# A change to a kernel

A Trainium2 kernel in Tile. Each change is traced through the code before it is run; then its result is given, and at the end why.

## The inputs

From the reference program:

~~~python
D_MODEL = 1024
BATCH = 1
SEQ = 1024
DEPTH = 2
CHUNK = 64
EPS = 1e-6
GMLP_BLOCK = 128
A_HEADS = 4
A_WIDTH = D_MODEL // 2
A_HEAD_DIM = A_WIDTH // A_HEADS
POOL_WINDOWS = (2, 4, 8, 16)
B_GROUPS = len(POOL_WINDOWS)
B_WIDTH = D_MODEL // 2
B_GROUP_DIM = B_WIDTH // B_GROUPS
AB_IN_WIDTH = 2 * A_WIDTH + B_WIDTH
AB_OUT_WIDTH = A_WIDTH + B_WIDTH
RWKV_HEAD_DIM = 64
RWKV_HEADS = D_MODEL // RWKV_HEAD_DIM
DECAY_RANK = max(32, round(1.8 * D_MODEL ** 0.5 / 32) * 32)
AAA_RANK = max(32, round(1.8 * D_MODEL ** 0.5 / 32) * 32)
MV_RANK = max(32, round(1.3 * D_MODEL ** 0.5 / 32) * 32)
GATE_RANK = max(32, round(0.6 * D_MODEL ** 0.8 / 32) * 32)
GN_EPS = 64e-5
FFN_HIDDEN = ((8 * D_MODEL // 3 + 255) // 256) * 256
N_EVEN = (DEPTH + 1) // 2
N_ODD = DEPTH // 2
kernel_name = "hybrid_gmlp_pool_rwkv7_stream_encoder"
~~~

The reference program's inputs, by name, type and shape:

~~~text
x: float32 [1, 1024, 1024]
mix_norm: float32 [2, 1024]
ffn_norm: float32 [2, 1024]
final_norm: float32 [1024]
ab_w_in: float32 [1, 1024, 1536]
ab_w_out: float32 [1, 1024, 1024]
sgu_gain: float32 [1, 512]
sgu_w_s: float32 [1, 4, 128, 128]
sgu_bias: float32 [1, 4, 128]
pool_w: float32 [1, 4, 128, 128]
pool_scale: float32 [1, 512]
rwkv_mu: float32 [1, 6, 1024]
rwkv_w_r: float32 [1, 1024, 1024]
rwkv_w_k: float32 [1, 1024, 1024]
rwkv_w_v: float32 [1, 1024, 1024]
rwkv_w_o: float32 [1, 1024, 1024]
rwkv_w0: float32 [1, 1024]
rwkv_w1: float32 [1, 1024, 64]
rwkv_w2: float32 [1, 64, 1024]
rwkv_a0: float32 [1, 1024]
rwkv_a1: float32 [1, 1024, 64]
rwkv_a2: float32 [1, 64, 1024]
rwkv_g1: float32 [1, 1024, 160]
rwkv_g2: float32 [1, 160, 1024]
rwkv_k_k: float32 [1, 1024]
rwkv_k_a: float32 [1, 1024]
rwkv_r_k: float32 [1, 16, 64]
rwkv_ln_w: float32 [1, 1024]
rwkv_ln_b: float32 [1, 1024]
rwkv_v0: float32 [0, 1024]
rwkv_v1: float32 [0, 1024, 32]
rwkv_v2: float32 [0, 32, 1024]
ffn_w_gate: float32 [2, 1024, 2816]
ffn_w_up: float32 [2, 1024, 2816]
ffn_w_down: float32 [2, 2816, 1024]
~~~

## The kernel

This version passes the check below. Parts that the changes do not touch are left out, as marked.

~~~python
import math
from contextlib import ExitStack
import concourse.bass as bass
import concourse.tile as tile
from concourse import mybir
from concourse.masks import make_identity
from concourse._compat import with_exitstack
F32 = mybir.dt.float32
F32R = mybir.dt.float32r
AF = mybir.ActivationFunctionType
ALU = mybir.AluOpType
PSUM = bass.MemoryType.PSUM
DRAM = bass.MemoryType.DRAM
P = 128
D = 1024
T = 1024
KT = D // P
HT = 512
NF = 2816 // P
EPS = 1e-6
GN_EPS = 64e-5
DEC = math.exp(-0.5)
WINS = (2, 4, 8, 16)
STOP = None
RATIO = 1.2
@with_exitstack
def tile_trunk(
    ctx: ExitStack,
    tc: tile.TileContext,
# ... lines 30 to 33 left out
):
    nc = tc.nc
    act, dve, pool, pe, sp = nc.scalar, nc.vector, nc.gpsimd, nc.tensor, nc.sync
    x = x.flatten_outer_dims()
    out = out.flatten_outer_dims()
    def open_pool(**kw):
        es = ExitStack()
        return es.enter_context(tc.tile_pool(reuse_waits="tile", **kw)), es
    def bc(ap, shape):
        return ap.to_broadcast(shape)
    const = ctx.enter_context(tc.tile_pool(name="const", bufs=1, side="left"))
    wst = ctx.enter_context(tc.tile_pool(name="wst", bufs=3, side="left"))
    dram = ctx.enter_context(tc.tile_pool(name="dram", bufs=1, space=DRAM))
    ident = const.tile([P, P], F32, name="ident")
    make_identity(nc, ident)
    ones = const.tile([P, P], F32, name="ones")
    pool.memset(ones, 1.0)
    onesd = const.tile([P, 1], F32, name="onesd")
    pool.memset(onesd, 1.0 / D)
    mhalf = const.tile([P, 16], F32, name="mhalf")
    pool.memset(mhalf, -0.5)
    C_MIX, C_FFN, C_MU, C_W0, C_A0, C_KK, C_KA, C_RK, C_LNB = 0, 16, 32, 80, 88, 96, 104, 112, 120
    vec = const.tile([P, P], F32, name="vec")
    vec2 = const.tile([P, 8], F32, name="vec2")
    omv = const.tile([P, P], F32, name="omv")
    hfv = const.tile([P, 16], F32, name="hfv")
    def col(c):
        return vec[:, c : c + 1]
    plan, raws, ready, pos = [], {}, {}, [0]
    def push(key, parts, view=lambda t: t, dest=None):
        plan.append((key, parts, view, dest))
    def load_at(i):
        if i >= len(plan) or i in raws:
            return
        raw = wst.tile([P, D], F32, tag="raw", name="raw")
        for dst, src in plan[i][1]:
            act.dma_start(dst(raw), src)
        raws[i] = raw
    def whl():
        return wst.tile([P, D], F32R, tag="whi", name="whi"), wst.tile([P, D], F32R, tag="wlo", name="wlo")
    def split_at(i):
        if i >= len(plan) or i in ready:
            return
        load_at(i)
        key, _, view, dest = plan[i]
        raw = raws[i]
        if dest == "raw":
            ready[i] = raw
            return
        to = (dest or whl)()
        if to is None:
            return
        hi, lo = to
        split(view(raw), view(hi), view(lo))
        ready[i] = hi, lo
    def take(key):
        i = pos[0]
        assert plan[i][0] == key, (plan[i][0], key)
        pos[0] += 1
        split_at(i)
        load_at(i + 1)
        load_at(i + 2)
        if plan[i][3] != "raw":
            split_at(i + 1)
        return ready.pop(i)
    def split(src, hi, lo, eng=None):
        act.activation(hi, src, AF.Copy)
        (eng or dve).tensor_tensor(out=lo, in0=src, in1=hi.bitcast(F32), op=ALU.subtract)
    def colblk(w, m, n=P):
        return [(
            lambda raw: raw.rearrange("p (k m) -> p k m", m=P)[:, :, :n],
            w[:, m : m + n].rearrange("(k p) m -> p k m", p=P),
        )]
    def rowblk(w, r0, n=P):
        return [(lambda raw: raw[:n], w[r0 : r0 + n, :])]
    def kpair(w, kp, c0):
        return [(
            lambda raw: raw.rearrange("p (k m) -> p k m", k=2),
            w[kp * 256 : (kp + 1) * 256, c0 : c0 + 512].rearrange("(k p) m -> p k m", p=P),
        )]
    def v3(t):
        return t.rearrange("p (k m) -> p k m", m=P)
    w_in, w_out_ = ab_w_in[0], ab_w_out[0]
    ORD_Z = [11, 10, 9, 8]
    for h in range(2):
        for kp in range(4):
            push(("v0", h, kp), kpair(w_in, kp, 512))
    for m in ORD_Z + [0, 1, 2, 3]:
        push(("in", m), colblk(w_in, m * P))
    for m in range(8):
        push(("out", m), colblk(w_out_, m * P))
    GROUPS = [list(range(a, min(a + 3, 18))) for a in range(0, 18, 3)] + [[18, 19], [20, 21]]
    def ffn_events():
        for gi, g in enumerate(GROUPS):
            for f in g:
                if gi == 0 or f != g[0]:
                    yield "g", f
                yield "u", f
            if gi + 1 < len(GROUPS):
                yield "g", GROUPS[gi + 1][0]
            yield "d", g
    dests = {}
    def push_ffn(l, h):
        for kind, f in ffn_events():
            if kind == "g":
                push(("g", l, h, f), colblk(ffn_w_gate[l], f * P))
            elif kind == "u":
                push(("u", l, h, f), colblk(ffn_w_up[l], f * P))
            else:
                for ff in f:
                    push(("d", l, h, ff), rowblk(ffn_w_down[l], ff * P), dest=lambda: dests["d"]())
    def push_proj(h):
        push(("wa1", h), [
            (lambda raw: v3(raw)[:, :, 0:64], rwkv_w1[0].rearrange("(k p) m -> p k m", p=P)),
            (lambda raw: v3(raw)[:, :, 64:128], rwkv_a1[0].rearrange("(k p) m -> p k m", p=P)),
        ], dest="raw")
        push(("wa2", h), [(lambda raw: raw[0:64], rwkv_w2[0]), (lambda raw: raw[64:128], rwkv_a2[0])],
             dest=lambda: dests["wa2"]())
        push(("g1", h), colblk(rwkv_g1[0], 0))
        push(("g1b", h), colblk(rwkv_g1[0], 128, 32), lambda t: v3(t)[:, :, :32])
        push(("g2", h), rowblk(rwkv_g2[0], 0))
        push(("g2b", h), rowblk(rwkv_g2[0], 128, 32), lambda t: t[:32])
        for m in range(8):
            push(("k", h, m), colblk(rwkv_w_k[0], m * P))
            push(("r", h, m), colblk(rwkv_w_r[0], m * P))
        for cb in range(2):
            for kp in range(4):
                push(("v", h, cb, kp), kpair(rwkv_w_v[0], kp, cb * 512))
    def push_o(h):
        for i in range(4):
            push(("y", h, i), [(lambda raw: raw.rearrange("p (k t) -> p k t", k=2), y_d[h][:, 2 * i : 2 * i + 2, :])],
                 dest=lambda i=i, h=h: dests[("y", h)](i) if ("y", h) in dests else None)
        for m in range(8):
            push(("o", h, m), colblk(rwkv_w_o[0], m * P))
    y_d = [dram.tile([P, KT, HT], F32, name=f"y_d{h}") for h in range(2)]
    push_ffn(0, 0)
    push_proj(0)
    push_ffn(0, 1)
    push_proj(1)
    push_o(0)
    push_ffn(1, 0)
    push_o(1)
    push_ffn(1, 1)
    nt = ctx.enter_context(tc.tile_pool(name="nt", bufs=1, side="left"))
    ha_pool, ha_es = open_pool(name="ha", bufs=1, side="left")
    hb_pool, hb_es = open_pool(name="hb", bufs=1, side="left")
    hB = hb_pool.tile([P, KT, HT], F32, name="hB")
    hA = ha_pool.tile([P, KT, HT], F32, name="hA")
    H = [hA, hB]
    h_d = [dram.tile([P, KT, HT], F32, name=f"h_d{h}") for h in range(2)]
    psum = {}
    def open_psum(name, tags):
        es = ExitStack()
        pl = es.enter_context(tc.tile_pool(name=name, bufs=1, space=PSUM, reuse_waits="tile"))
        psum["pool"], psum["tags"] = pl, tags
        return es
    def pst(tag):
        t, n = psum["tags"][tag]
        return psum["pool"].tile([P, HT], F32, tag=t, bufs=n, name=t)
    def mmt():
        return pst("mm")
    def auxt():
        return pst("aux")
    DENSE = {"mm": ("mm", 5), "aux": ("aux", 3)}
    MIXED = {"mm": ("mm", 3), "aux": ("sm", 3), "sm": ("sm", 3)}
    PROJ = {"mm": ("mm", 3), "aux": ("aux", 4), "bo": ("bo", 1)}
    ps_es = open_psum("psd0", DENSE)
    def hsl(h):
        return slice(h * HT, (h + 1) * HT)
    def mm3(o, whi, wlo, xhi, xlo, first, last):
        pe.matmul(o, whi, xhi, start=first, stop=False)
        pe.matmul(o, whi, xlo, start=False, stop=False)
        pe.matmul(o, wlo, xhi, start=False, stop=last)
    def rsqrt(t):
        pool.tensor_tensor(out=t, in0=t, in1=mhalf[:, : t.shape[1]], op=ALU.pow)
    def norm_scale(h):
        acc = nt.tile([P, HT], F32, tag="nacc", bufs=1, name="nacc")
        act.activation(acc, H[h][:, 0, :], AF.Square)
        for k in range(1, KT):
            sq = nt.tile([P, HT], F32, tag="nsq", bufs=2, name="nsq")
            act.activation(sq, H[h][:, k, :], AF.Square)
            dve.tensor_tensor(out=acc, in0=acc, in1=sq, op=ALU.add)
        st = auxt()
        for j in range(4):
            pe.matmul(st[:, j : j + 1], acc[:, j * P : (j + 1) * P], onesd, start=True, stop=True)
        rs = nt.tile([P, 4], F32, tag="nrs", bufs=1, name="nrs")
        dve.tensor_scalar(out=rs, in0=st[:, 0:4], scalar1=EPS, scalar2=None, op0=ALU.add)
        rsqrt(rs)
        dg = nt.tile([P, 4, P], F32, tag="nsq", bufs=2, name="ndg")
        dve.tensor_tensor(
            out=dg, in0=bc(ident.unsqueeze(1), [P, 4, P]), in1=bc(rs.unsqueeze(2), [P, 4, P]), op=ALU.mult
        )
        b = auxt()
        pe.matmul(b, ones, dg.rearrange("p a b -> p (a b)"), start=True, stop=True)
        return b
    def norm_split(h, c0, pool_):
        b = norm_scale(h)
        hi = pool_.tile([P, KT, HT], F32R, tag="ahi", name="ahi")
        lo = pool_.tile([P, KT, HT], F32R, tag="alo", name="alo")
        for k in range(KT):
            hn = nt.tile([P, HT], F32, tag="nsq", bufs=2, name="hn")
            dve.scalar_tensor_tensor(
                out=hn, in0=H[h][:, k, :], scalar=col(c0 + k), in1=b, op0=ALU.mult, op1=ALU.mult
            )
            act.activation(hi[:, k, :], hn, AF.Copy)
            dve.tensor_tensor(out=lo[:, k, :], in0=hn, in1=hi[:, k, :].bitcast(F32), op=ALU.subtract)
        return hi, lo
    def dense(o, whi, wlo, xhi, xlo):
        wh, wl = v3(whi), v3(wlo)
        for k in range(KT):
            mm3(o, wh[:, k, :], wl[:, k, :], xhi[:, k, :], xlo[:, k, :], k == 0, k == KT - 1)
    def residual(m, h, o):
        dve.tensor_tensor(out=H[h][:, m, :], in0=H[h][:, m, :], in1=o, op=ALU.add)
    for tt in range(8):
        xt = wst.tile([P, D], F32, tag="raw", name="xt")
        sp.dma_start(xt, x[tt * P : (tt + 1) * P, :])
        for q in range(2):
            o = auxt()
# ... lines 252 to 254 left out
            dst = H[tt // 4][:, q * 4 : q * 4 + 4, (tt % 4) * P : (tt % 4 + 1) * P]
            src = o.rearrange("p (a b) -> p a b", b=P)
            if q == 0:
                dve.tensor_copy(dst, src)
            else:
                act.activation(dst, src, AF.Copy)
        if tt == 0:
            vrow = wst.tile([P, D], F32, tag="raw", name="vrow")
            vl = vrow[:, :P]
            def ld(c, src, n):
                act.dma_start(vl[c : c + n], src)
            ld(C_MIX, mix_norm.rearrange("l (k p) -> (l k) p", p=P), 16)
            ld(C_FFN, ffn_norm.rearrange("l (k p) -> (l k) p", p=P), 16)
            ld(C_MU, rwkv_mu[0].rearrange("l (k p) -> (l k) p", p=P), 48)
            ld(C_W0, rwkv_w0[0].rearrange("(k p) -> k p", p=P), 8)
# ... lines 270 to 286 left out
    actp, actp_es = open_pool(name="act0", bufs=2, side="right")
    l0, l0_es = open_pool(name="l0", bufs=1, side="right")
    wsT = l0.tile([P, 4, P], F32, name="wsT")
    pw = l0.tile([P, 4, P], F32, name="pw")
    bsb = l0.tile([P, 4, P], F32, name="bsb")
    ws = wst.tile([P, D], F32, tag="raw", name="ws")
# ... lines 293 to 300 left out
    tcnt = l0.tile([P, 16], F32, name="tcnt")
# ... lines 302 to 304 left out
    hn = [norm_split(h, C_MIX, actp) for h in range(2)]
    vt = [l0.tile([P, HT], F32, tag="vz", bufs=8, name="vt") for _ in range(8)]
    vss = l0.tile([P, 8], F32, name="vss")
    for h in range(2):
# ... lines 309 to 320 left out
        for j in range(4):
            act.activation(vt[h * 4 + j], ops[j], AF.Gelu)
            sq = nt.tile([P, HT], F32, tag="nsq", bufs=2, name="vsq")
# ... lines 324 to 330 left out
    mx = l0.tile([P, 4, T], F32, name="mx")
# ... lines 332 to 345 left out
    for m in ORD_Z:
# ... lines 347 to 350 left out
        for h in range(2):
            zq = l0.tile([P, HT], F32, tag="vz", bufs=8, name="zq")
# ... lines 353 to 355 left out
            zp = l0.tile([P, 16 + HT], F32, tag="zp", bufs=3, name="zp")
# ... lines 357 to 363 left out
            while w < win:
                n = l0.tile([P, 16 + HT], F32, tag="zw", bufs=2, name="zw")
# ... lines 366 to 374 left out
            dve.scalar_tensor_tensor(
                out=zq, in0=s[:, 16:], scalar=1.0 / win, in1=zp[:, 16:], op0=ALU.mult, op1=ALU.subtract,
            )
            o2 = auxt()
            pe.matmul(o2, pw[:, g, :], zq, start=True, stop=True)
            act.activation(zq, o2, AF.Copy, scale=vec2[:, 4 + g : 5 + g])
    for m in range(4):
        whi, wlo = take(("in", m))
        for h in range(2):
            o = mmt()
            dense(o, whi, wlo, *hn[h])
            u = l0.tile([P, HT], F32, tag="u", bufs=2, name="u")
            act.activation(u, o, AF.Gelu)
            dve.tensor_tensor(out=mx[:, m, hsl(h)], in0=mx[:, m, hsl(h)], in1=u, op=ALU.mult)
    ys = []
    for h in range(2):
        hi = actp.tile([P, KT, HT], F32R, tag="ahi", name="yhi")
        lo = actp.tile([P, KT, HT], F32R, tag="alo", name="ylo")
        ys.append((hi, lo))
        for k in (4, 5, 6, 7, 0, 1, 2, 3):
            src = zt[k - 4, h] if k >= 4 else mx[:, k, hsl(h)]
            act.activation(hi[:, k, :], src, AF.Copy)
            dve.tensor_tensor(out=lo[:, k, :], in0=src, in1=hi[:, k, :].bitcast(F32), op=ALU.subtract)
    KORD = (4, 5, 6, 7, 0, 1, 2, 3)
    def out_block(w, xs, h, m, kord):
        wh, wl = v3(w[0]), v3(w[1])
        o = mmt()
        for i, k in enumerate(kord):
            mm3(o, wh[:, k, :], wl[:, k, :], xs[0][:, k, :], xs[1][:, k, :], i == 0, i == KT - 1)
        residual(m, h, o)
    order = [(m, h) for m in range(6) for h in range(2)] + [(6, 0), (7, 0), (6, 1), (7, 1)]
    wo = {}
    for m, h in order:
        if m not in wo:
            wo[m] = take(("out", m))
        out_block(wo[m], ys[h], h, m, KORD)
    l0_es.close()
    actp_es.close()
    def dump(h):
        for j in range(4):
            tt = h * 4 + j
            for q in range(2):
                o = auxt()
                for jj in range(4):
                    pe.transpose(o[:, jj * P : (jj + 1) * P], H[h][:, q * 4 + jj, j * P : (j + 1) * P], ident)
                ot = wst.tile([P, D], F32, tag="raw", name="ot")
                dve.tensor_copy(ot[:, :512], o)
                sp.dma_start(out[tt * P : (tt + 1) * P, q * 512 : (q + 1) * 512], ot[:, :512])
    def fin_all():
        for e in pools[::-1]:
            e.close()
    pools = [ha_es, hb_es, ps_es]
    if STOP == "mix0":
        dump(0)
        dump(1)
        return fin_all()
    def ffn(l, h, actp, fp):
        hn = norm_split(h, C_FFN + 8 * l, actp)
        dests["d"] = lambda: (fp.tile([P, D], F32R, tag="wdhi", bufs=3, name="wdhi"),
                              fp.tile([P, D], F32R, tag="wdlo", bufs=3, name="wdlo"))
        yield
        sg, hid = {}, {}
        for kind, f in ffn_events():
            if kind == "g":
                wg = take(("g", l, h, f))
                o = mmt()
                dense(o, *wg, *hn)
                sg[f] = fp.tile([P, HT], F32, tag="sg", bufs=2, name="sg")
                act.activation(sg[f], o, AF.Silu)
                yield
            elif kind == "u":
                wu = take(("u", l, h, f))
                o = mmt()
                dense(o, *wu, *hn)
                s = sg.pop(f)
                dve.tensor_tensor(out=s, in0=s, in1=o, op=ALU.mult)
                hi = fp.tile([P, HT], F32R, tag="hidhi", bufs=3, name="hidhi")
                lo = fp.tile([P, HT], F32R, tag="hidlo", bufs=3, name="hidlo")
                act.activation(hi, s, AF.Copy)
                dve.tensor_tensor(out=lo, in0=s, in1=hi.bitcast(F32), op=ALU.subtract)
                hid[f] = (hi, lo)
                yield
            else:
                wd = {}
                for ff in f:
                    wd[ff] = take(("d", l, h, ff))
                for m in range(KT):
                    o = mmt()
                    ms = slice(m * P, (m + 1) * P)
                    for i, ff in enumerate(f):
                        mm3(o, wd[ff][0][:, ms], wd[ff][1][:, ms], *hid[ff], i == 0, i == len(f) - 1)
                    residual(m, h, o)
                    yield
    def drive(dense_gen, side_gen=None, ratio=1.0):
        due = 0.0
        for _ in dense_gen:
            due += ratio
            while side_gen is not None and due >= 1.0:
                due -= 1.0
                if next(side_gen, "end") == "end":
                    side_gen = None
        if side_gen is not None:
            for _ in side_gen:
                pass
    def open_ffn(name):
        a, aes = open_pool(name="act" + name, bufs=1, side="right")
        f, fes = open_pool(name="ffn" + name, bufs=1, side="right")
        return a, f, (fes, aes)
    NCH = T // 64
    ar_d = [dram.tile([8, P, 8, 2, 64], F32, name=f"ar_d{h}") for h in range(2)]
    bk_d = [dram.tile([8, P, 8, 2, 64], F32, name=f"bk_d{h}") for h in range(2)]
    v_d = [dram.tile([HT, D], F32, name=f"v_d{h}") for h in range(2)]
    g_d = [dram.tile([P, KT, HT], F32, name=f"g_d{h}") for h in range(2)]
    x1_d = [dram.tile([8, 2, 32, 8, 32], F32, name=f"x1_d{h}") for h in range(2)]
    xt_d = [dram.tile([8, 2, 2, 32, 8, 32], F32, name=f"xt_d{h}") for h in range(2)]
    at_d = [dram.tile([8, P, HT], F32, name=f"at_d{h}") for h in range(2)]
    pct = const.tile([P, NCH, 8], F32, name="pct")
    bon = const.tile([P, 8, 16], F32, name="bon")
    hlast = const.tile([P, KT, 1], F32, name="hlast")
    def c64(t):
        return t.rearrange("p (c t) -> p c t", t=64)
    def dense2(o, whi, wlo, xs, n=P):
        wh, wl = v3(whi), v3(wlo)
        for k in range(KT):
            mm3(o, wh[:, k, :n], wl[:, k, :n], xs[k][0], xs[k][1], k == 0, k == KT - 1)
    def sigm(dst, th):
        pool.tensor_scalar(out=dst, in0=th, scalar1=0.5, scalar2=0.5, op0=ALU.mult, op1=ALU.add)
    def project(h, last_h_pool):
        np_, np_es = open_pool(name=f"np{h}", bufs=1, side="right")
        hn1 = np_.tile([P, KT, 1 + HT], F32, name="hn1")
        if h == 0:
            pool.memset(hn1[:, :, 0:1], 0.0)
        else:
            pool.tensor_copy(hn1[:, :, 0:1], hlast)
        b = norm_scale(h)
# ... lines 510 to 512 left out
            )
        if h == 0:
            pool.tensor_copy(hlast, hn1[:, :, HT : HT + 1])
        sp.dma_start(h_d[h], H[h])
        last_h_pool.close()
        ep, ep_es = open_pool(name=f"ep{h}", bufs=1, side="right")
        rp, rp_es = open_pool(name=f"rp{h}", bufs=1, side="right")
        def tmp(tag, bufs=1, shape=None, dt=F32):
            return ep.tile(shape or [P, HT], dt, tag=tag, bufs=bufs, name=tag)
        def xpair():
            return (rp.tile([P, HT + 2], F32R, tag="xhi", bufs=16, name="xhi"),
                    rp.tile([P, HT + 2], F32R, tag="xlo", bufs=16, name="xlo"))
        w2 = tmp("w2hi", 1, [P, D], F32R), tmp("w2lo", 1, [P, D], F32R)
        w2hi, w2lo = w2
        dests["wa2"] = lambda: w2
        raw = take(("wa1", h))
        wsc = [tmp(tg, 1, [P, D]) for tg in ("xi", "xti")]
        r4, s4 = v3(raw), [v3(w) for w in wsc]
        for w, vv in zip(s4, (omv, vec)):
            for j, i in enumerate((1, 4)):
                m = vv[:, C_MU + 8 * i : C_MU + 8 * i + 8]
                sl = slice(j * 64, j * 64 + 64)
                pool.tensor_tensor(out=w[:, :, sl], in0=r4[:, :, sl], in1=bc(m.unsqueeze(2), [P, 8, 64]), op=ALU.mult)
        wcur, wprv = whl(), whl()
        split(wsc[0], *wcur)
        split(wsc[1], *wprv)
        o = mmt()
        n = 0
        for k in range(KT):
            xh, xl = xpair()
            split(hn1[:, k, :], xh[:, : 1 + HT], xl[:, : 1 + HT], pool if k % 2 else dve)
            for (wh, wl), c0 in ((wcur, 1), (wprv, 0)):
                sl = slice(c0, c0 + HT)
                mm3(o, v3(wh)[:, k, :], v3(wl)[:, k, :], xh[:, sl], xl[:, sl], n == 0, n == 15)
                n += 1
        twhi, twlo = tmp("twhi", 1, dt=F32R), tmp("twlo", 1, dt=F32R)
        t = tmp("kkn", 2)
        act.activation(t[0:64], o[0:64], AF.Tanh)
        act.activation(t[64:128], o[64:128], AF.Copy)
        split(t, twhi, twlo)
        def mix(i):
            res = []
# ... lines 555 to 621 left out
        def bonus(p, kt):
            for j in range(4):
                pe.matmul(
                    bo[:, j * 16 + 2 * p : j * 16 + 2 * p + 2], kt[:, j * P : (j + 1) * P], ind2, start=True, stop=True
                )
        def late(p, ar, bk, kt):
            interact(p, ar, bk)
            bonus(p, kt)
            if p % 4 == 3:
                invert(h, p - 3, iats[0], tmp)
        for p in range(KT):
# ... lines 633 to 687 left out
            dve.tensor_tensor(out=bk[:, :, 0, :], in0=c64(kkn), in1=c64(em), op=ALU.mult)
            sp.dma_start(bk_d[h][:, 0:64, p].rearrange("c q s j -> q c s j"), bk[0:64])
            sp.dma_start(bk_d[h][:, 64:128, p, 0].rearrange("c q j -> q c j"), bk[64:128, :, 1])
            sp.dma_start(bk_d[h][:, 64:128, p, 1].rearrange("c q j -> q c j"), bk[64:128, :, 0])
            dve.tensor_tensor(out=ar[:, :, 1, :], in0=c64(o), in1=c64(epx), op=ALU.mult)
            dve.scalar_tensor_tensor(out=kt, in0=o, scalar=col(C_RK + p), in1=kt, op0=ALU.mult, op1=ALU.mult)
            sp.dma_start(ar_d[h][:, :, p].rearrange("c q s j -> q c s j"), ar)
            prev = (p, ar, bk, kt)
        late(*prev)
        dve.tensor_copy(bon[:, h * 4 : h * 4 + 4, :], bo[:, 0:64].rearrange("p (a b) -> p a b", b=16))
        xs = mix(3)
        for cb in range(2):
            os_ = [(mmt, auxt)[(j + 2 * cb) // 2 % 2]() for j in range(4)]
            for kp in range(4):
                whi, wlo = take(("v", h, cb, kp))
                whi, wlo = (w.rearrange("p (k m) -> p k m", k=2) for w in (whi, wlo))
                for kk in range(2):
# ... lines 705 to 710 left out
            for j in range(4):
                t = tmp("mixt", 2)
                act.activation(t, os_[j], AF.Copy)
                sp.dma_start(v_d[h][j * P : (j + 1) * P, cb * 512 : (cb + 1) * 512], t)
        rp_es.close()
        ep_es.close()
        np_es.close()
    def invert(h, p0, iat, tmp):
        xi = tmp("xi", 1, [P, 32, 32])
        xf = xi.rearrange("p i c -> p (i c)")
        pool.memset(xf, 0.0)
        pool.memset(xf[:, 0:1024:33], 1.0)
        for j in range(31):
            n = 31 - j
            t = tmp("it", 1, [P, 256])[:, : n * (j + 1)].rearrange("p (i c) -> p i c", c=j + 1)
            sh = [P, n, j + 1]
            dve.tensor_tensor(
                out=t, in0=bc(iat[:, j, j + 1 : 32].unsqueeze(2), sh), in1=bc(xi[:, j, 0 : j + 1].unsqueeze(1), sh),
                op=ALU.mult,
            )
            xs = xi[:, j + 1 : 32, 0 : j + 1]
            dve.tensor_tensor(out=xs, in0=xs, in1=t, op=ALU.add)
        xti = tmp("xti", 1, [P, 32, 32])
        dve.tensor_copy(xti, xi.rearrange("p i c -> p c i"))
        for pj in range(4):
            for r in range(2):
                for q in range(2):
                    b0 = ((pj * 2 + r) * 2 + q) * 8
                    if q == 0:
                        sp.dma_start(x1_d[h][:, r, :, p0 + pj, :], xi[b0 : b0 + 8])
                    sp.dma_start(xt_d[h][:, r, q, :, p0 + pj, :], xti[b0 : b0 + 8])
    rows = [slice(0, 64), slice(64, 128)]
    W = {}
    def b8(t):
        return bc(t.unsqueeze(1), [P, 8, 64])
    gm = const.tile([P, P], F32, name="gm")
    pool.memset(gm, 1.0)
    for b in range(2):
        for c0, cmp in ((0, ALU.is_gt), (64, ALU.is_ge)):
            v = gm[rows[b], c0 : c0 + 64]
            pool.affine_select(
                out=v, in_=v, pattern=[[1, 64]], compare_op=cmp, fill=0.0, base=0, channel_multiplier=-1
            )
    state_d = const.tile([P, 8, 64], F32, name="state_d")
    pool.memset(state_d, 0.0)
    yps = {}
    def recur(h, wp):
        def wt(tag, bufs, shape):
            return wp.tile(shape, F32, tag=tag, bufs=bufs, name=tag)
        def smt():
            return pst("sm").rearrange("p (a b) -> p a b", b=64)
# ... lines 762 to 764 left out
        S = [state_d]
        def prod(lhs, rhs):
            o = smt()
            for p in range(8):
                for r in range(2):
                    pe.matmul(o[rows[r], p, :], lhs(r, p), rhs(r, p), start=True, stop=True)
            return o
        def prep(c):
# ... lines 773 to 780 left out
            XT = wt("XT", 2, [P, 8, 64])
# ... lines 782 to 843 left out
        def chain(c):
# ... lines 845 to 847 left out
            Q = wt("Q", 1, [P, 8, 64])
# ... lines 849 to 868 left out
            if c % 2 == 0:
                ypair[0] = psum["pool"].tile([P, 2, 8, 64], F32, tag="y", bufs=1, name="yp")
# ... lines 871 to 879 left out
        def post(jj):
            yp = ypair[0]
            j = h * 4 + jj
            gch = wt("gch", 1, [P, 8, P])
            sp.dma_start(gch, g_d[h][:, :, jj * P : (jj + 1) * P])
            vch = wt("vch", 1, [P, 8, 2, 64])
            sp.dma_start(vch, v_d[h][jj * P : (jj + 1) * P, :].rearrange("t (p r d) -> t p r d", r=2, d=64))
            st = wt("st", 1, [P, 2, 8, 6])
            for r in range(2):
                for p in range(8):
                    dve.bn_stats(out=st[:, r, p, :], in_=yp[:, r, p, :])
            sts = st.rearrange("p a b s -> p (a b) s")
            mean, dm, var = (wt(n, 1, [P, 16]) for n in ("mean", "dm", "var"))
            me, mo, ve, vo = (sts[:, :, i] for i in (1, 4, 2, 5))
            dve.tensor_tensor(out=mean, in0=me, in1=mo, op=ALU.add)
            dve.tensor_tensor(out=dm, in0=me, in1=mo, op=ALU.subtract)
            dve.tensor_tensor(out=var, in0=ve, in1=vo, op=ALU.add)
            dve.scalar_tensor_tensor(out=dm, in0=dm, scalar=16.0, in1=dm, op0=ALU.mult, op1=ALU.mult)
            dve.tensor_tensor(out=var, in0=var, in1=dm, op=ALU.add)
            dve.tensor_scalar(out=var, in0=var, scalar1=1.0 / 64, scalar2=GN_EPS, op0=ALU.mult, op1=ALU.add)
            rsqrt(var)
            dve.scalar_tensor_tensor(out=mean, in0=mean, scalar=-0.5, in1=var, op0=ALU.mult, op1=ALU.mult)
            yield
            ysb = wt("ysb", 1, [P, 8, 2, 64])
            for r in range(2):
                for p in range(8):
                    i = r * 8 + p
                    act.activation(
                        ysb[:, p, r, :], yp[:, r, p, :], AF.Identity, scale=var[:, i : i + 1], bias=mean[:, i : i + 1]
                    )
            yield
            yf, vf = (t.rearrange("t p r d -> t (p r d)") for t in (ysb, vch))
            pool.tensor_tensor(out=yf, in0=yf, in1=lnw, op=ALU.mult)
            v16 = vch.rearrange("t p r d -> t (p r) d")
            pool.tensor_tensor(out=v16, in0=v16, in1=bc(bon[:, j, :].unsqueeze(2), [P, 16, 64]), op=ALU.mult)
            pool.tensor_tensor(out=yf, in0=yf, in1=vf, op=ALU.add)
            yield
            for q in range(2):
                o = pst("sm").rearrange("p (a b) -> p a b", b=P)
                for i in range(4):
                    pe.transpose(o[:, i, :], yf[:, (q * 4 + i) * P : (q * 4 + i + 1) * P], ident)
                for i in range(4):
                    m = q * 4 + i
                    dve.scalar_tensor_tensor(
                        out=gch[:, m, :], in0=o[:, i, :], scalar=col(C_LNB + m), in1=gch[:, m, :],
                        op0=ALU.add, op1=ALU.mult,
                    )
                yield
            sp.dma_start(y_d[h][:, :, jj * P : (jj + 1) * P], gch)
        yield from prep(0)
        for c in range(8):
            yield from chain(c)
            if c < 7:
                yield from prep(c + 1)
            if c % 2 == 1:
                yield from post(c // 2)
    sp.dma_start(h_d[1], H[1])
    hb_es.close()
    pools.remove(hb_es)
    a, f, es = open_ffn("0a")
    drive(ffn(0, 0, a, f))
    for e in es:
        e.close()
    ps_es.close()
    ps_es = open_psum("psp0", PROJ)
    project(0, ha_es)
    pools.remove(ha_es)
    ps_es.close()
    ps_es = open_psum("psm0", MIXED)
    hb_pool, hb_es = open_pool(name="hb", bufs=1, side="left")
    H[1] = hb_pool.tile([P, KT, HT], F32, name="hB")
    sp.dma_start(H[1], h_d[1])
    wp, wp_es = open_pool(name="wp0", bufs=1, side="left")
    a, f, es = open_ffn("0b")
    drive(ffn(0, 1, a, f), recur(0, wp), RATIO)
    for e in es:
        e.close()
    wp_es.close()
    ps_es.close()
    ps_es = open_psum("psp1", PROJ)
    project(1, hb_es)
    ps_es.close()
    def out_proj(h, actp):
        hi = actp.tile([P, KT, HT], F32R, tag="ahi", name="yhi")
        lo = actp.tile([P, KT, HT], F32R, tag="alo", name="ylo")
        dests["y", h] = lambda i: [t[:, 2 * i : 2 * i + 2, :].rearrange("p k t -> p (k t)") for t in (hi, lo)]
        for i in range(4):
            take(("y", h, i))
        yield
        for m in range(KT):
            out_block(take(("o", h, m)), (hi, lo), h, m, range(KT))
            yield
    def final(h):
        for j in range(4):
            tt = h * 4 + j
            os_ = []
            ss = nt.tile([P, 2], F32, tag="fss", bufs=2, name="fss")
            for q in range(2):
                o = auxt()
                os_.append(o)
                for jj in range(4):
                    pe.transpose(o[:, jj * P : (jj + 1) * P], H[h][:, q * 4 + jj, j * P : (j + 1) * P], ident)
                sq = nt.tile([P, HT], F32, tag="nsq", bufs=2, name="fsq")
                act.activation(sq, o, AF.Square, accum_out=ss[:, q : q + 1])
            dve.tensor_tensor(out=ss[:, 0:1], in0=ss[:, 0:1], in1=ss[:, 1:2], op=ALU.add)
            dve.tensor_scalar(
                out=ss[:, 0:1], in0=ss[:, 0:1], scalar1=1.0 / D, scalar2=EPS, op0=ALU.mult, op1=ALU.add
            )
            rsqrt(ss[:, 0:1])
            ot = wst.tile([P, D], F32, tag="raw", name="ot")
            for q in range(2):
                cs = slice(q * 512, (q + 1) * 512)
                dve.scalar_tensor_tensor(
                    out=ot[:, cs], in0=os_[q], scalar=ss[:, 0:1], in1=fgb[:, cs], op0=ALU.mult, op1=ALU.mult
                )
            sp.dma_start(out[tt * P : (tt + 1) * P, :], ot)
    def layer1(h, a, f, hp):
        H[h] = hp.tile([P, KT, HT], F32, tag="h", name="h1")
        sp.dma_start(H[h], h_d[h])
        yield from out_proj(h, a)
        if STOP == "mix1":
            dump(h)
        yield from ffn(1, h, a, f)
    ps_es = open_psum("psm1", MIXED)
    wp, wp_es = open_pool(name="wp1", bufs=1, side="left")
    a, f, es = open_ffn("1")
    hp, hp_es = open_pool(name="h1a", bufs=1, side="right")
    drive(layer1(0, a, f, hp), recur(1, wp), RATIO)
    wp_es.close()
    ps_es.close()
    ps_es = open_psum("psd2", DENSE)
    hp2, hp2_es = open_pool(name="h1b", bufs=1, side="left")
    fgb_pool, fgb_es = open_pool(name="fgb", bufs=1, side="left")
    fgb = fgb_pool.tile([P, D], F32, name="fgb")
    act.dma_start(fgb, final_norm.partition_broadcast(P))
    end = {"mix1": lambda h: None, "ffn1": dump}.get(STOP, final)
    end(0)
    drive(layer1(1, a, f, hp2))
    end(1)
    fgb_es.close()
    hp2_es.close()
    hp_es.close()
    for e in es:
        e.close()
    ps_es.close()
_INS = [
    "x", "mix_norm", "ffn_norm", "final_norm", "ab_w_in", "ab_w_out", "sgu_gain", "sgu_w_s", "sgu_bias",
    "pool_w", "pool_scale", "rwkv_mu", "rwkv_w_r", "rwkv_w_k", "rwkv_w_v", "rwkv_w_o", "rwkv_w0", "rwkv_w1",
# ... lines 1028 to 1030 left out
_OUTS = [((1, 1024, 1024), "float32")]
def kernel(**inputs):
    import numpy as _np
    import concourse.bacc as _bacc
    import concourse.tile as _tile
    from concourse import mybir as _mybir
    from concourse.bass_utils import run_bass_kernel_spmd as _run
    nc = _bacc.Bacc("TRN2", target_bir_lowering=False, num_devices=1)
    arrays, args = {}, []
    for name in _INS:
        a = _np.ascontiguousarray(inputs[name])
        arrays[f"in_{name}_dram"] = a
        args.append(nc.dram_tensor(f"in_{name}_dram", a.shape, _mybir.dt.from_np(a.dtype), kind="ExternalInput").ap())
    for i, (shape, dtype) in enumerate(_OUTS):
        dt = _mybir.dt.from_np(_np.dtype(dtype))
        args.append(nc.dram_tensor(f"out_{i}_dram", shape, dt, kind="ExternalOutput").ap())
    with _tile.TileContext(nc) as tc:
# ... lines 1048 to 1051 left out
~~~

## The check

Each version is built for the chip and then run in the instruction-level simulator with its race detector on. The run must end, and the outputs must be finite and agree with the reference within bounds. A version can fail by a data race, a semaphore race, a deadlock, NaN or inf, wrong values, a read of memory that it has not written, or a refusal by the build. The simulator fills memory that was never written with NaN and refuses most reads of bytes that still belong to an earlier tile. Tile gives a tile its slot at its first write; tiles of one tag take their slots in the order in which the code first writes them, while other ready work may be reordered; a deadlock over slots is found when the kernel is built. The race detector takes semaphore waits and drains, with what follows from them, as order. Queue order serves between TensorE's matmuls and transposes, except in the row-tile case below; on another engine it does not order a compute instruction's write after an earlier compute instruction's read, whatever the distance. It also counts as data races, when nothing orders them, two engines on one PSUM bank and 32-partition quadrant, reads included; two matmuls from different row tiles of one tiling mode into one bank and quadrant; and two Pool instructions in which different Q7 cores both read or both write the same 16 partitions, the cores being counted from each operand's start partition. A wait on an engine's compute instruction covers its earlier compute instructions. Most reads of SBUF or PSUM bytes last written under another tensor's name are refused, padding included.

## Change 1, to the kernel above

~~~diff
--- before.py
+++ after.py
@@ -23,6 +23,8 @@
 WINS = (2, 4, 8, 16)
 STOP = None
 RATIO = 1.2
+N0B = 1
+N1A = 6
 @with_exitstack
 def tile_trunk(
     ctx: ExitStack,
@@ -60,10 +62,11 @@
     def col(c):
         return vec[:, c : c + 1]
     plan, raws, ready, pos = [], {}, {}, [0]
+    acts, dests = set(), {}
     def push(key, parts, view=lambda t: t, dest=None):
         plan.append((key, parts, view, dest))
     def load_at(i):
-        if i >= len(plan) or i in raws:
+        if i >= len(plan) or i in raws or (plan[i][0][0] in acts and plan[i][0][0] not in dests):
             return
         raw = wst.tile([P, D], F32, tag="raw", name="raw")
         for dst, src in plan[i][1]:
@@ -75,15 +78,14 @@
         if i >= len(plan) or i in ready:
             return
         load_at(i)
+        if i not in raws:
+            return
         key, _, view, dest = plan[i]
         raw = raws[i]
         if dest == "raw":
             ready[i] = raw
             return
-        to = (dest or whl)()
-        if to is None:
-            return
-        hi, lo = to
+        hi, lo = (dest or whl)()
         split(view(raw), view(hi), view(lo))
         ready[i] = hi, lo
     def take(key):
@@ -92,7 +94,8 @@
         pos[0] += 1
         split_at(i)
         load_at(i + 1)
-        load_at(i + 2)
+        if i + 1 in raws:
+            load_at(i + 2)
         if plan[i][3] != "raw":
             split_at(i + 1)
         return ready.pop(i)
@@ -120,21 +123,21 @@
             push(("v0", h, kp), kpair(w_in, kp, 512))
     for m in ORD_Z + [0, 1, 2, 3]:
         push(("in", m), colblk(w_in, m * P))
-    for m in range(8):
-        push(("out", m), colblk(w_out_, m * P))
+    for hf in range(2):
+        for m in range(8):
+            push(("out", hf, m), colblk(w_out_, m * P))
     GROUPS = [list(range(a, min(a + 3, 18))) for a in range(0, 18, 3)] + [[18, 19], [20, 21]]
-    def ffn_events():
-        for gi, g in enumerate(GROUPS):
+    def ffn_events(groups):
+        for gi, g in enumerate(groups):
             for f in g:
                 if gi == 0 or f != g[0]:
                     yield "g", f
                 yield "u", f
-            if gi + 1 < len(GROUPS):
-                yield "g", GROUPS[gi + 1][0]
+            if gi + 1 < len(groups):
+                yield "g", groups[gi + 1][0]
             yield "d", g
-    dests = {}
-    def push_ffn(l, h):
-        for kind, f in ffn_events():
+    def push_ffn(l, h, groups=GROUPS):
+        for kind, f in ffn_events(groups):
             if kind == "g":
                 push(("g", l, h, f), colblk(ffn_w_gate[l], f * P))
             elif kind == "u":
@@ -159,20 +162,31 @@
         for cb in range(2):
             for kp in range(4):
                 push(("v", h, cb, kp), kpair(rwkv_w_v[0], kp, cb * 512))
+    def push_act(key, src):
+        acts.add(key)
+        for i in range(4):
+            push((key, i), [(lambda raw: raw.rearrange("p (k t) -> p k t", k=2), src[:, 2 * i : 2 * i + 2, :])],
+                 dest=lambda i=i: dests[key](i))
     def push_o(h):
-        for i in range(4):
-            push(("y", h, i), [(lambda raw: raw.rearrange("p (k t) -> p k t", k=2), y_d[h][:, 2 * i : 2 * i + 2, :])],
-                 dest=lambda i=i, h=h: dests[("y", h)](i) if ("y", h) in dests else None)
+        push_act(("y", h), y_d[h])
         for m in range(8):
             push(("o", h, m), colblk(rwkv_w_o[0], m * P))
+    G0B = GROUPS[:N0B], GROUPS[N0B:]
+    G1A = GROUPS[:N1A], GROUPS[N1A:]
     y_d = [dram.tile([P, KT, HT], F32, name=f"y_d{h}") for h in range(2)]
+    n0_d = dram.tile([P, KT, HT], F32, name="n0_d")
+    n1_d = dram.tile([P, KT, HT], F32, name="n1_d")
     push_ffn(0, 0)
+    push_ffn(0, 1, G0B[0])
     push_proj(0)
-    push_ffn(0, 1)
+    push_act("n0", n0_d)
+    push_ffn(0, 1, G0B[1])
+    push_o(0)
     push_proj(1)
-    push_o(0)
-    push_ffn(1, 0)
+    push_act("n1", n1_d)
+    push_ffn(1, 0, G1A[0])
     push_o(1)
+    push_ffn(1, 0, G1A[1])
     push_ffn(1, 1)
     nt = ctx.enter_context(tc.tile_pool(name="nt", bufs=1, side="left"))
     ha_pool, ha_es = open_pool(name="ha", bufs=1, side="left")
@@ -180,7 +194,7 @@
     hB = hb_pool.tile([P, KT, HT], F32, name="hB")
     hA = ha_pool.tile([P, KT, HT], F32, name="hA")
     H = [hA, hB]
-    h_d = [dram.tile([P, KT, HT], F32, name=f"h_d{h}") for h in range(2)]
+    h_d = {(h, i): dram.tile([P, KT, HT], F32, name=f"h_d{h}{i}") for h in range(2) for i in range(2)}
     psum = {}
     def open_psum(name, tags):
         es = ExitStack()
@@ -226,18 +240,28 @@
         b = auxt()
         pe.matmul(b, ones, dg.rearrange("p a b -> p (a b)"), start=True, stop=True)
         return b
-    def norm_split(h, c0, pool_):
+    def act_tiles(pool_):
+        return [pool_.tile([P, KT, HT], F32R, tag=t, name=t) for t in ("ahi", "alo")]
+    def norm_split(h, c0, pool_=None, spill=None):
         b = norm_scale(h)
-        hi = pool_.tile([P, KT, HT], F32R, tag="ahi", name="ahi")
-        lo = pool_.tile([P, KT, HT], F32R, tag="alo", name="alo")
+        if pool_ is not None:
+            hi, lo = act_tiles(pool_)
         for k in range(KT):
             hn = nt.tile([P, HT], F32, tag="nsq", bufs=2, name="hn")
             dve.scalar_tensor_tensor(
                 out=hn, in0=H[h][:, k, :], scalar=col(c0 + k), in1=b, op0=ALU.mult, op1=ALU.mult
             )
-            act.activation(hi[:, k, :], hn, AF.Copy)
-            dve.tensor_tensor(out=lo[:, k, :], in0=hn, in1=hi[:, k, :].bitcast(F32), op=ALU.subtract)
-        return hi, lo
+            if pool_ is not None:
+                split(hn, hi[:, k, :], lo[:, k, :])
+            if spill is not None:
+                sp.dma_start(spill[:, k, :], hn)
+        return (hi, lo) if pool_ is not None else None
+    def stream_act(key, pool_):
+        tiles = act_tiles(pool_)
+        dests[key] = lambda i: [t[:, 2 * i : 2 * i + 2, :].rearrange("p k t -> p (k t)") for t in tiles]
+        for i in range(4):
+            take((key, i))
+        return tiles
     def dense(o, whi, wlo, xhi, xlo):
         wh, wl = v3(whi), v3(wlo)
         for k in range(KT):
@@ -402,12 +426,9 @@
         for i, k in enumerate(kord):
             mm3(o, wh[:, k, :], wl[:, k, :], xs[0][:, k, :], xs[1][:, k, :], i == 0, i == KT - 1)
         residual(m, h, o)
-    order = [(m, h) for m in range(6) for h in range(2)] + [(6, 0), (7, 0), (6, 1), (7, 1)]
-    wo = {}
-    for m, h in order:
-        if m not in wo:
-            wo[m] = take(("out", m))
-        out_block(wo[m], ys[h], h, m, KORD)
+    for h in range(2):
+        for m in range(KT):
+            out_block(take(("out", h, m)), ys[h], h, m, KORD)
     l0_es.close()
     actp_es.close()
     def dump(h):
@@ -428,13 +449,11 @@
         dump(0)
         dump(1)
         return fin_all()
-    def ffn(l, h, actp, fp):
-        hn = norm_split(h, C_FFN + 8 * l, actp)
+    def ffn(l, h, hn, fp, groups=GROUPS):
         dests["d"] = lambda: (fp.tile([P, D], F32R, tag="wdhi", bufs=3, name="wdhi"),
                               fp.tile([P, D], F32R, tag="wdlo", bufs=3, name="wdlo"))
-        yield
         sg, hid = {}, {}
-        for kind, f in ffn_events():
+        for kind, f in ffn_events(groups):
             if kind == "g":
                 wg = take(("g", l, h, f))
                 o = mmt()
@@ -476,10 +495,6 @@
         if side_gen is not None:
             for _ in side_gen:
                 pass
-    def open_ffn(name):
-        a, aes = open_pool(name="act" + name, bufs=1, side="right")
-        f, fes = open_pool(name="ffn" + name, bufs=1, side="right")
-        return a, f, (fes, aes)
     NCH = T // 64
     ar_d = [dram.tile([8, P, 8, 2, 64], F32, name=f"ar_d{h}") for h in range(2)]
     bk_d = [dram.tile([8, P, 8, 2, 64], F32, name=f"bk_d{h}") for h in range(2)]
@@ -500,7 +515,10 @@
     def sigm(dst, th):
         pool.tensor_scalar(out=dst, in0=th, scalar1=0.5, scalar2=0.5, op0=ALU.mult, op1=ALU.add)
     def project(h, last_h_pool):
+        ep, ep_es = open_pool(name=f"ep{h}", bufs=1, side="right")
         np_, np_es = open_pool(name=f"np{h}", bufs=1, side="right")
+        def tmp(tag, bufs=1, shape=None, dt=F32):
+            return ep.tile(shape or [P, HT], dt, tag=tag, bufs=bufs, name=tag)
         hn1 = np_.tile([P, KT, 1 + HT], F32, name="hn1")
         if h == 0:
             pool.memset(hn1[:, :, 0:1], 0.0)
@@ -513,12 +531,12 @@
             )
         if h == 0:
             pool.tensor_copy(hlast, hn1[:, :, HT : HT + 1])
-        sp.dma_start(h_d[h], H[h])
+        if h == 0:
+            sp.dma_start(h_d[0, 0], H[0])
+        else:
+            sp.dma_start(h_d[1, 1], H[1])
         last_h_pool.close()
-        ep, ep_es = open_pool(name=f"ep{h}", bufs=1, side="right")
         rp, rp_es = open_pool(name=f"rp{h}", bufs=1, side="right")
-        def tmp(tag, bufs=1, shape=None, dt=F32):
-            return ep.tile(shape or [P, HT], dt, tag=tag, bufs=bufs, name=tag)
         def xpair():
             return (rp.tile([P, HT + 2], F32R, tag="xhi", bufs=16, name="xhi"),
                     rp.tile([P, HT + 2], F32R, tag="xlo", bufs=16, name="xlo"))
@@ -713,8 +731,8 @@
                 act.activation(t, os_[j], AF.Copy)
                 sp.dma_start(v_d[h][j * P : (j + 1) * P, cb * 512 : (cb + 1) * 512], t)
         rp_es.close()
+        np_es.close()
         ep_es.close()
-        np_es.close()
     def invert(h, p0, iat, tmp):
         xi = tmp("xi", 1, [P, 32, 32])
         xf = xi.rearrange("p i c -> p (i c)")
@@ -933,41 +951,11 @@
                 yield from prep(c + 1)
             if c % 2 == 1:
                 yield from post(c // 2)
-    sp.dma_start(h_d[1], H[1])
-    hb_es.close()
-    pools.remove(hb_es)
-    a, f, es = open_ffn("0a")
-    drive(ffn(0, 0, a, f))
-    for e in es:
-        e.close()
-    ps_es.close()
-    ps_es = open_psum("psp0", PROJ)
-    project(0, ha_es)
-    pools.remove(ha_es)
-    ps_es.close()
-    ps_es = open_psum("psm0", MIXED)
-    hb_pool, hb_es = open_pool(name="hb", bufs=1, side="left")
-    H[1] = hb_pool.tile([P, KT, HT], F32, name="hB")
-    sp.dma_start(H[1], h_d[1])
-    wp, wp_es = open_pool(name="wp0", bufs=1, side="left")
-    a, f, es = open_ffn("0b")
-    drive(ffn(0, 1, a, f), recur(0, wp), RATIO)
-    for e in es:
-        e.close()
-    wp_es.close()
-    ps_es.close()
-    ps_es = open_psum("psp1", PROJ)
-    project(1, hb_es)
-    ps_es.close()
     def out_proj(h, actp):
-        hi = actp.tile([P, KT, HT], F32R, tag="ahi", name="yhi")
-        lo = actp.tile([P, KT, HT], F32R, tag="alo", name="ylo")
-        dests["y", h] = lambda i: [t[:, 2 * i : 2 * i + 2, :].rearrange("p k t -> p (k t)") for t in (hi, lo)]
-        for i in range(4):
-            take(("y", h, i))
+        ys = stream_act(("y", h), actp)
         yield
         for m in range(KT):
-            out_block(take(("o", h, m)), (hi, lo), h, m, range(KT))
+            out_block(take(("o", h, m)), ys, h, m, range(KT))
             yield
     def final(h):
         for j in range(4):
@@ -993,35 +981,75 @@
                     out=ot[:, cs], in0=os_[q], scalar=ss[:, 0:1], in1=fgb[:, cs], op0=ALU.mult, op1=ALU.mult
                 )
             sp.dma_start(out[tt * P : (tt + 1) * P, :], ot)
-    def layer1(h, a, f, hp):
-        H[h] = hp.tile([P, KT, HT], F32, tag="h", name="h1")
-        sp.dma_start(H[h], h_d[h])
-        yield from out_proj(h, a)
-        if STOP == "mix1":
-            dump(h)
-        yield from ffn(1, h, a, f)
+    def reload(pool_, h, src):
+        H[h] = pool_.tile([P, KT, HT], F32, tag="h", name="h")
+        sp.dma_start(H[h], src)
+    a, a_es = open_pool(name="act0a", bufs=1, side="right")
+    f, f_es = open_pool(name="ffn0", bufs=1, side="right")
+    b, b_es = open_pool(name="act0b", bufs=1, side="left")
+    hnA = norm_split(0, C_FFN, a)
+    drive(ffn(0, 0, hnA, f))
+    hnB = norm_split(1, C_FFN, b, n0_d)
+    drive(ffn(0, 1, hnB, f, G0B[0]))
+    sp.dma_start(h_d[1, 0], H[1])
+    for e in (b_es, hb_es, f_es, a_es, ps_es):
+        e.close()
+    ps_es = open_psum("psp0", PROJ)
+    project(0, ha_es)
+    ps_es.close()
+    ps_es = open_psum("psm0", MIXED)
+    hb_pool, hb_es = open_pool(name="hb1", bufs=1, side="left")
+    wp, wp_es = open_pool(name="wp0", bufs=1, side="left")
+    a, a_es = open_pool(name="act1", bufs=1, side="right")
+    f, f_es = open_pool(name="ffn1", bufs=1, side="right")
+    hnB = stream_act("n0", a)
+    reload(hb_pool, 1, h_d[1, 0])
+    drive(ffn(0, 1, hnB, f, G0B[1]), recur(0, wp), RATIO)
+    f_es.close()
+    wp_es.close()
+    ps_es.close()
+    ps_es = open_psum("psd1", DENSE)
+    ha_pool, ha_es = open_pool(name="ha1", bufs=1, side="right")
+    reload(ha_pool, 0, h_d[0, 0])
+    drive(out_proj(0, a))
+    norm_split(0, C_FFN + 8, spill=n1_d)
+    sp.dma_start(h_d[0, 1], H[0])
+    if STOP == "mix1":
+        dump(0)
+    ha_es.close()
+    a_es.close()
+    ps_es.close()
+    ps_es = open_psum("psp1", PROJ)
+    project(1, hb_es)
+    ps_es.close()
     ps_es = open_psum("psm1", MIXED)
     wp, wp_es = open_pool(name="wp1", bufs=1, side="left")
-    a, f, es = open_ffn("1")
-    hp, hp_es = open_pool(name="h1a", bufs=1, side="right")
-    drive(layer1(0, a, f, hp), recur(1, wp), RATIO)
+    a, a_es = open_pool(name="act2", bufs=1, side="right")
+    f, f_es = open_pool(name="ffn2", bufs=1, side="right")
+    hp, hp_es = open_pool(name="ha2", bufs=1, side="right")
+    hnA = stream_act("n1", a)
+    reload(hp, 0, h_d[0, 1])
+    drive(ffn(1, 0, hnA, f, G1A[0]), recur(1, wp), RATIO)
     wp_es.close()
     ps_es.close()
     ps_es = open_psum("psd2", DENSE)
-    hp2, hp2_es = open_pool(name="h1b", bufs=1, side="left")
+    b, b_es = open_pool(name="act3", bufs=1, side="left")
+    hb_pool, hb_es = open_pool(name="hb2", bufs=1, side="left")
     fgb_pool, fgb_es = open_pool(name="fgb", bufs=1, side="left")
     fgb = fgb_pool.tile([P, D], F32, name="fgb")
     act.dma_start(fgb, final_norm.partition_broadcast(P))
+    reload(hb_pool, 1, h_d[1, 1])
+    drive(out_proj(1, b))
+    if STOP == "mix1":
+        dump(1)
+    hnB = norm_split(1, C_FFN + 8, b)
     end = {"mix1": lambda h: None, "ffn1": dump}.get(STOP, final)
+    drive(ffn(1, 0, hnA, f, G1A[1]))
     end(0)
-    drive(layer1(1, a, f, hp2))
+    drive(ffn(1, 1, hnB, f))
     end(1)
-    fgb_es.close()
-    hp2_es.close()
-    hp_es.close()
-    for e in es:
+    for e in (fgb_es, hb_es, b_es, hp_es, f_es, a_es, ps_es):
         e.close()
-    ps_es.close()
 _INS = [
     "x", "mix_norm", "ffn_norm", "final_norm", "ab_w_in", "ab_w_out", "sgu_gain", "sgu_w_s", "sgu_bias",
     "pool_w", "pool_scale", "rwkv_mu", "rwkv_w_r", "rwkv_w_k", "rwkv_w_v", "rwkv_w_o", "rwkv_w0", "rwkv_w1",
~~~

### Trace

1. The hunks, in order.
 - Constants `N0B = 1`, `N1A = 6`.
 - `dests` moves up, beside a new `acts`. `load_at` skips an activation entry whose destination is not registered, `split_at` returns if nothing was loaded, and `take` guards the second prefetch (tags `raw`, `whi`, `wlo`).
 - The `out` weights are pushed once per half; `ffn_events` and `push_ffn` take a group list.
 - `push_act`, new DRAM tiles `n0_d` and `n1_d`, reordered plan; `h_d` becomes four DRAM tiles.
 - `norm_split` may spill and may have no SBUF target; `act_tiles` and `stream_act` are new.
 - The out-block order is half by half.
 - `ffn` takes `hn`; its first `yield` and `open_ffn` go.
 - `project` opens `ep` before `np`, and closes in the reverse order.
 - The driver is rewritten: pools act0a, ffn0, act0b, hb1, act1, ffn1, ha1, act2, ffn2, ha2, act3, hb2; PSUM scope psd1.

2. Keys in the plan. `push((key, i), ...)` with `key = ("y", h)` gives `(("y", 0), 0)`, so `plan[i][0][0]` is `("y", 0)`, the member of `acts`. For `"n0"` it is `"n0"`. Weight keys start with "g", "u", "d", "v0", "in", "out", "wa1" and so on; none is in `acts`. `stream_act` takes `(key, i)`, the same tuple. The source slice is evaluated inside the loop and `i=i` is bound in `dest`, so late binding does no harm.

3. Does the take order equal the push order? Pushed: ffn(0,0); ffn(0,1) group [0,1,2]; proj 0; n0; ffn(0,1) groups from [3,4,5]; y/o 0; proj 1; n1; ffn(1,0) groups 0..5; y/o 1; ffn(1,0) groups [18,19],[20,21]; ffn(1,1). The driver runs exactly this list. In each sublist `gi == 0` refers to the sublist on both sides, because both call `ffn_events(groups)`. Second part of ffn(1,0): g18 u18 g19 u19 g20 d18 d19 u20 g21 u21 d20 d21, the same in push and take. `out` is pushed (0,0..7),(1,0..7) and taken so. The assert in `take` holds.

4. Could a prefetch read a DRAM activation before it is written? At `take(("v", 0, 1, 3))`, `load_at(i + 1)` meets n0 with `"n0"` not in `dests`: it returns, the guard blocks i+2, and `split_at` returns at `if i not in raws`. One take earlier, i+1 is already loaded and i+2 is the skipped n0. At the last down weight of the ffn before out_proj(0) the next key is `("y", 0)`, again unregistered. `stream_act` registers before its first take; `drive` has drained `recur` by then, so the y_d writes precede the reads in program order. n0_d is written by the eight `spill[:, k, :]` stores, all of [P, 8, 512], before any load. The same holds for n1_d. These are Tile DRAM tiles, whose tracked dependencies become semaphore waits. The Trainium skill's DMA page says queue order alone does not order dependent DMAs, so the wait matters; no manual bypass is present here.

5. Can a stale `dests` closure hand out a tile of a closed pool? "wa2" of the first projection is stale before `project(1)`. The last `take(("o", 0, 7))` splits only i+1 = wa1, which is "raw"; i+2 = wa2 is loaded, not split. `take(("wa1", 1))` skips the split because its own dest is "raw", and `dests["wa2"]` has been reset before it. "d": each ffn part begins with g events, and `ffn` sets `dests["d"]` on its first step, before any split of a d entry. No stale call occurs.

6. Raw slots (3). After the last d of group [0,1,2], wa1 and wa2 hold two; project takes g1 as the third. That is the pattern formerly met after ffn(0,0). Before `end(0)`, the last take is d21 of (1,0): g(1,1,0) is loaded and split, u(1,1,0) is loaded and pending. One slot is pending, so `ot` tiles use the two others. The old code kept both y entries pending there and left only one. In `stream_act`, take 0 loads entries 0, 1, 2 and splits 0 and 1; take 1 loads 3. No raw waits for a reader that comes behind its own successor.

7. Values. hnB is computed from H[1] before any residual of ffn(0,1), and n0_d carries that fp32 `hn`; splitting it again gives the same hi and lo. H[1] after group 0 goes to `h_d[1, 0]` and is reloaded before groups 1.. add to it. Project(0) stores H[0] to `h_d[0, 0]`, reloaded for out_proj(0); the normalised copy goes to n1_d with `C_FFN + 8`, H[0] to `h_d[0, 1]`, then `reload(hp, 0, ...)`. Project(1) stores H[1], complete after ffn(0,1), to `h_d[1, 1]`. `hlast` comes from project(0), still earlier. For ffn(1,0) part two, hnA lives in act2, which stays open and gets no second allocation. All 22 hidden blocks are added once per layer and half.

8. Tile lifetimes. act3 has one buffer per tag: `ys` for out_proj(1,b), then the hnB pair. The last reader of `ys` is the m = 7 block, issued before the new first write; and `norm_scale` needs its residual anyway. Closes. `nsq` has 2 buffers; each `hn` gains an SP store as a reader, which delays the slot but depends on nothing later. In the spill-only call the ACT and DVE readers are absent and the store is the sole reader.

9. Pool stacks. Left at project(0): b_es and hb_es closed, so `ha` is on top when `last_h_pool.close()` runs. Right: ep, np, rp, closed rp, np, ep. Next left hb1, wp0; right act1, ffn1; f and wp close, ha1 goes above act1, then ha_es and a_es close, leaving hb1 on top of the left for project(1). Last phase left act3, hb2, fgb; right act2, ffn2, ha2; the final tuple closes each side from the top.

10. Space per partition. ffn: 12 + 12 + 4 + 6 + 6 = 40 KiB; an activation pair 32; H 16. First phase: base + 16 + 16 + 32 + 32 + 40 = base + 136. Last phase: base + 32 + 16 + 4 + 32 + 40 + 16 = base + 140. The unchanged mixer holds base + 32 (H) + 64 (act0, two buffers) + at least 52 (wsT, pw, bsb 6; vz 16; mx 16; zp 6; zw 4; u 4) = base + 148, which fits. The mixed phases hold the same sets as before. In project, ha beside ep and np is 16 KiB, less than the 64-plus KiB of rp that follows. PSUM psd1 is 5 + 3 = 8 banks.

11. Legality and names. `split(hn, hi[:, k, :], lo[:, k, :])` bitcasts a slice, the previous lines' form. The spill moves fp32 from SBUF to fp32 DRAM on SP, with no cast, hence legal for HWDGE. Outer `b`, `a`, `f` are not read by inner functions except through their own locals. `fgb` is bound before `end(0)`.

12. Left-out lines of prep, chain, mix and kernel decide nothing new in sight; the hidden lines around the hn1 computation in project are unchanged. In mixed scopes the norm's `aux` use of tag `sm` has gone, so fewer tiles compete with recur; the missing first `yield` only shifts its start by one event.

13. Weighing: no fault was found. The riskiest new access is the prefetch of n0_d, n1_d and y_d; `plan[i][0][0] not in dests` in `load_at` closes it. The remaining doubt is the changed interleave and slot scheduling at scope changes. The forecast is a pass.

Verdict before the run: it passes the check (chance of passing: 86 in 100).

### Result

The version passed the check.

## Why change 1 passed

A near version produced NaN or inf:

~~~text
NonfiniteError: y_d0_78 has 32768 nan elements, 25%
~~~

From that version to this one:

~~~diff
--- before.py
+++ after.py
@@ -63,8 +63,9 @@
         return vec[:, c : c + 1]
     plan, raws, ready, pos = [], {}, {}, [0]
+    acts, dests = set(), {}
     def push(key, parts, view=lambda t: t, dest=None):
         plan.append((key, parts, view, dest))
     def load_at(i):
-        if i >= len(plan) or i in raws:
+        if i >= len(plan) or i in raws or (plan[i][0][0] in acts and plan[i][0][0] not in dests):
             return
         raw = wst.tile([P, D], F32, tag="raw", name="raw")
@@ -78,4 +79,6 @@
             return
         load_at(i)
+        if i not in raws:
+            return
         key, _, view, dest = plan[i]
         raw = raws[i]
@@ -83,8 +86,5 @@
             ready[i] = raw
             return
-        to = (dest or whl)()
-        if to is None:
-            return
-        hi, lo = to
+        hi, lo = (dest or whl)()
         split(view(raw), view(hi), view(lo))
         ready[i] = hi, lo
@@ -95,5 +95,6 @@
         split_at(i)
         load_at(i + 1)
-        load_at(i + 2)
+        if i + 1 in raws:
+            load_at(i + 2)
         if plan[i][3] != "raw":
             split_at(i + 1)
@@ -136,5 +137,4 @@
                 yield "g", groups[gi + 1][0]
             yield "d", g
-    dests = {}
     def push_ffn(l, h, groups=GROUPS):
         for kind, f in ffn_events(groups):
@@ -164,7 +164,8 @@
                 push(("v", h, cb, kp), kpair(rwkv_w_v[0], kp, cb * 512))
     def push_act(key, src):
+        acts.add(key)
         for i in range(4):
             push((key, i), [(lambda raw: raw.rearrange("p (k t) -> p k t", k=2), src[:, 2 * i : 2 * i + 2, :])],
-                 dest=lambda i=i: dests[key](i) if key in dests else None)
+                 dest=lambda i=i: dests[key](i))
     def push_o(h):
         push_act(("y", h), y_d[h])
~~~

The easiest place to break was the prefetch of `y_d[0]` at the end of the first mixed phase. The plan now puts `push_o(0)` straight after `push_ffn(0, 1, G0B[1])`. `take` on d20 calls `load_at(i + 2)`, which is the first y entry, and d21 reaches the first two. Both takes come before the last eight of the part's 94 dense yields, while `recur(0, wp)` may still have stores to issue. Tile orders a load only after writes already traced, so a load traced too early reads unwritten DRAM.

The near version guarded only the split: `dests[key](i) if key in dests else None`. Its load had already been issued. One y entry is 128 × 2 × 512 = 131072 elements, and one `post` store covers 128 of the 512 columns. The message's 32768, 25%, is therefore exactly one missing store, likely that of `post(3)`. The message does not name the load.

The passing version refuses the load itself by `plan[i][0][0] in acts and plan[i][0][0] not in dests`. `stream_act` registers the key only after `drive` has drained `recur`. The earlier passing kernel had `push_proj(1)` between ffn(0,1) and `push_o(0)`. Its `y_d[1]` prefetch came late in 118 dense yields, likely after `recur(1)` had ended. The rule comes from the code and the message.

On a chip. No chip run of this version is shown, and a pass in the simulator leaves that open.

The trace in hindsight. The forecast was right. Step 4 decided it: an unregistered key stops the load, and `drive` drains `recur` before `stream_act` registers it. It tested the guard on n0 and y_d, the very read on which the near version broke, and step 13 ranked it first. Step 12 rested partly on the left-out `prep` and `chain`, so how many side steps remain at the d20 take cannot be counted; with the guard that number no longer matters. The pass settles, for the checker, the doubt about interleave and slot scheduling at scope changes.

To carry over. When a reordered weight plan also streams activations from DRAM, find the earliest take whose look-ahead reaches each such entry, and check that every store to it is already traced. A guard on the later split does not hold back the load.
